# PEER routing on the Vector engine: top-16, candidate and pick steps regrouped into two half-head passes, with later gate steps

A Trainium2 kernel in raw Bass, reviewed for correctness before it was run.

## The reference

~~~python
import jax, jax.numpy as jnp
from jax import lax
import numpy as np
D_MODEL = 1024
BATCH = 1
SEQ = 1024
DEPTH = 1
CHUNK = 64
N_META = 16
HEAD_DIM = 64
SB_HEADS = 8
SWA_HEADS = 8
SWA_KV_HEADS = 2
SWA_GROUP = SWA_HEADS // SWA_KV_HEADS
SB_WIDTH = SB_HEADS * HEAD_DIM
SWA_WIDTH = SWA_HEADS * HEAD_DIM
SWA_KV_WIDTH = SWA_KV_HEADS * HEAD_DIM
MIX_WIDTH = SB_WIDTH + SWA_WIDTH
IN_WIDTH = 3 * SB_WIDTH + SWA_WIDTH + 2 * SWA_KV_WIDTH
IN_SPLITS = (SB_WIDTH, 2 * SB_WIDTH, 3 * SB_WIDTH, 3 * SB_WIDTH + SWA_WIDTH,
             3 * SB_WIDTH + SWA_WIDTH + SWA_KV_WIDTH)
SB_BLOCK = 128
WINDOW = 128
WINDOW_CHUNKS = WINDOW // CHUNK
ROPE_THETA = 10000.0
PEER_HEADS = 8
PEER_N_KEYS = 128
PEER_N_EXPERTS = PEER_N_KEYS * PEER_N_KEYS
PEER_KEY_DIM = 128
PEER_HALF = PEER_KEY_DIM // 2
PEER_TOPK = 16
PEER_TOKEN_BLOCK = 128
RMS_EPS = 1e-6
kernel_name = 'hybrid_stickbreak_swa_sink_peer_block'
def rmsnorm(x, gain):
    xf = x.astype(jnp.float32)
    y = xf * lax.rsqrt(jnp.mean(xf * xf, axis=-1, keepdims=True) + RMS_EPS)
    return (y * gain.astype(jnp.float32)).astype(x.dtype)
def rope(x, pos):
    half = HEAD_DIM // 2
    inv_freq = ROPE_THETA ** (-jnp.arange(half, dtype=jnp.float32) / half)
    ang = pos.astype(jnp.float32)[:, None] * inv_freq[None, :]
    cos = jnp.cos(ang)[None, :, None, :]
    sin = jnp.sin(ang)[None, :, None, :]
    xf = x.astype(jnp.float32)
    x1, x2 = xf[..., :half], xf[..., half:]
    return jnp.concatenate([x1 * cos - x2 * sin, x2 * cos + x1 * sin], axis=-1).astype(x.dtype)
def stick_breaking_attention(q, k, v):
    L = q.shape[2]
    n_blk = -(-L // SB_BLOCK)
    pad = n_blk * SB_BLOCK - L
    padw = ((0, 0), (0, 0), (0, pad), (0, 0))
    q, k, v = jnp.pad(q, padw), jnp.pad(k, padw), jnp.pad(v, padw)
    scale = HEAD_DIM ** -0.5
    outs = []
    for i in range(n_blk):
        kv_len = (i + 1) * SB_BLOCK
        q_i = q[:, :, i * SB_BLOCK:kv_len]
        k_i, v_i = k[:, :, :kv_len], v[:, :, :kv_len]
        z = jnp.einsum('bhqd,bhkd->bhqk', q_i, k_i).astype(jnp.float32) * scale
        t_idx = i * SB_BLOCK + jnp.arange(SB_BLOCK)
        s_idx = jnp.arange(kv_len)
        mask = s_idx[None, :] < t_idx[:, None]
        log_fail = jnp.where(mask, -jax.nn.softplus(z), 0.0)
        later_fail = lax.cumsum(log_fail, axis=3, reverse=True) - log_fail
        w = jnp.where(mask, jnp.exp(jax.nn.log_sigmoid(z) + later_fail), 0.0)
        outs.append(jnp.einsum('bhqk,bhkd->bhqd', w.astype(v.dtype), v_i))
    return jnp.concatenate(outs, axis=2)[:, :, :L]
def _sink_attend(qx, kx, vx, mask, sink):
    s = jnp.einsum('bcqkgd,bcskd->bckgqs', qx, kx).astype(jnp.float32) * (HEAD_DIM ** -0.5)
    s = jnp.where(mask[None, :, None, None, None, :], s, -jnp.inf)
    sk = jnp.broadcast_to(sink[None, None, :, :, None, None], s.shape[:-1] + (1,))
    p = jax.nn.softmax(jnp.concatenate([s, sk], axis=-1), axis=-1)[..., :-1]
    return jnp.einsum('bckgqs,bcskd->bcqkgd', p.astype(vx.dtype), vx)
def sliding_window_sink_attention(q, k, v, sinks):
    B, L = q.shape[0], q.shape[1]
    n_real = L - N_META
    nc = n_real // CHUNK
    n_prev = WINDOW_CHUNKS - 1
    sink = sinks.astype(jnp.float32).reshape(SWA_KV_HEADS, SWA_GROUP)
    qg = q.reshape(B, L, SWA_KV_HEADS, SWA_GROUP, HEAD_DIM)
    o_meta = _sink_attend(qg[:, None, :N_META], k[:, None, :N_META], v[:, None, :N_META],
                          jnp.ones((1, N_META), dtype=bool), sink)
    o_meta = o_meta.reshape(B, N_META, SWA_WIDTH)
    qr = qg[:, N_META:].reshape(B, nc, CHUNK, SWA_KV_HEADS, SWA_GROUP, HEAD_DIM)
    def band(t):
        tc = t[:, N_META:].reshape(B, nc, CHUNK, SWA_KV_HEADS, HEAD_DIM)
        tp = jnp.pad(tc, ((0, 0), (n_prev, 0), (0, 0), (0, 0), (0, 0)))
        win = jnp.concatenate([tp[:, j:j + nc] for j in range(WINDOW_CHUNKS)], axis=2)
        meta = jnp.broadcast_to(t[:, None, :N_META], (B, nc, N_META, SWA_KV_HEADS, HEAD_DIM))
        return jnp.concatenate([meta, win], axis=2)
    offset = jnp.repeat(jnp.arange(WINDOW_CHUNKS) - n_prev, CHUNK)
    valid = (jnp.arange(nc)[:, None] + offset[None, :]) >= 0
    mask = jnp.concatenate([jnp.ones((nc, N_META), dtype=bool), valid], axis=1)
    o_real = _sink_attend(qr, band(k), band(v), mask, sink).reshape(B, n_real, SWA_WIDTH)
    return jnp.concatenate([o_meta, o_real], axis=1)
def hybrid_mixer(h, ln, w_in, sb_norm, swa_norm, sinks, w_out):
    B, L = h.shape[0], h.shape[1]
    xn = rmsnorm(h, ln)
    proj = xn @ w_in
    qa, ka, va, qb, kb, vb = jnp.split(proj, IN_SPLITS, axis=-1)
    heads_a = lambda t: t.reshape(B, L, SB_HEADS, HEAD_DIM).transpose(0, 2, 1, 3)
    o_a = stick_breaking_attention(heads_a(qa), heads_a(ka), heads_a(va))
    o_a = o_a.transpose(0, 2, 1, 3).reshape(B, L, SB_WIDTH)
    pos = jnp.arange(L)
    qb = rope(qb.reshape(B, L, SWA_HEADS, HEAD_DIM), pos)
    kb = rope(kb.reshape(B, L, SWA_KV_HEADS, HEAD_DIM), pos)
    vb = vb.reshape(B, L, SWA_KV_HEADS, HEAD_DIM)
    o_b = sliding_window_sink_attention(qb, kb, vb, sinks)
    o = jnp.concatenate([rmsnorm(o_a, sb_norm), rmsnorm(o_b, swa_norm)], axis=-1)
    return o @ w_out
def peer_ffn(x, w_query, sub_keys, expert_u, expert_v):
    B, S, D = x.shape
    T = B * S
    n_blk = -(-T // PEER_TOKEN_BLOCK)
    t = jnp.pad(x.reshape(T, D), ((0, n_blk * PEER_TOKEN_BLOCK - T), (0, 0)))
    t = t.reshape(n_blk, PEER_TOKEN_BLOCK, D)
    def block(tb):
        q = (tb @ w_query).reshape(PEER_TOKEN_BLOCK, PEER_HEADS, 2, PEER_HALF)
        s = jnp.einsum('thpd,hpnd->thpn', q, sub_keys)
        s1, i1 = lax.top_k(s[:, :, 0], PEER_TOPK)
        s2, i2 = lax.top_k(s[:, :, 1], PEER_TOPK)
        cand_s = (s1[..., :, None] + s2[..., None, :]).reshape(PEER_TOKEN_BLOCK, PEER_HEADS, PEER_TOPK * PEER_TOPK)
        cand_i = (i1[..., :, None] * PEER_N_KEYS + i2[..., None, :]).reshape(PEER_TOKEN_BLOCK, PEER_HEADS, PEER_TOPK * PEER_TOPK)
        top_s, pos = lax.top_k(cand_s, PEER_TOPK)
        idx = jnp.take_along_axis(cand_i, pos, axis=-1)
        g = jax.nn.softmax(top_s.astype(jnp.float32), axis=-1)
        u = expert_u[idx]
        act = jax.nn.gelu(jnp.einsum('thkd,td->thk', u, tb).astype(jnp.float32), approximate=False)
        coef = (g * act).astype(tb.dtype)
        return jnp.einsum('thk,thkd->td', coef, expert_v[idx])
    out = lax.map(block, t).reshape(n_blk * PEER_TOKEN_BLOCK, D)[:T]
    return out.reshape(B, S, D)
def setup_inputs(seed: int = 0) -> dict:
    key = jax.random.key(seed)
    ks = jax.random.split(key, 16)
    f32 = jnp.float32
    nrm = lambda k, shape, s: jax.random.normal(k, shape, f32) * s
    return {
        'x': nrm(ks[0], (BATCH, SEQ, D_MODEL), 1.0),
        'meta_tokens': nrm(ks[1], (N_META, D_MODEL), 1.0),
        'ln_mix': 1.0 + nrm(ks[2], (DEPTH, D_MODEL), 0.02),
        'w_in': nrm(ks[3], (DEPTH, D_MODEL, IN_WIDTH), D_MODEL ** -0.5),
        'sb_out_norm': 1.0 + nrm(ks[4], (DEPTH, SB_WIDTH), 0.02),
        'swa_out_norm': 1.0 + nrm(ks[5], (DEPTH, SWA_WIDTH), 0.02),
        'sinks': nrm(ks[6], (DEPTH, SWA_HEADS), 0.5),
        'w_out': nrm(ks[7], (DEPTH, MIX_WIDTH, D_MODEL), MIX_WIDTH ** -0.5),
        'ln_ffn': 1.0 + nrm(ks[8], (DEPTH, D_MODEL), 0.02),
        'peer_query': nrm(ks[9], (DEPTH, D_MODEL, PEER_HEADS * PEER_KEY_DIM), D_MODEL ** -0.5),
        'peer_sub_keys': nrm(ks[10], (DEPTH, PEER_HEADS, 2, PEER_N_KEYS, PEER_HALF), PEER_HALF ** -0.5),
        'expert_u': nrm(ks[11], (DEPTH, PEER_N_EXPERTS, D_MODEL), D_MODEL ** -0.5),
        'expert_v': nrm(ks[12], (DEPTH, PEER_N_EXPERTS, D_MODEL), 0.1),
        'final_norm': 1.0 + nrm(ks[13], (D_MODEL,), 0.02),
    }
def reference(x, meta_tokens, ln_mix, w_in, sb_out_norm, swa_out_norm, sinks, w_out,
              ln_ffn, peer_query, peer_sub_keys, expert_u, expert_v, final_norm):
    b = x.shape[0]
    meta = jnp.broadcast_to(meta_tokens.astype(x.dtype)[None], (b, N_META, D_MODEL))
    h = jnp.concatenate([meta, x], axis=1)
    for layer in range(DEPTH):
        h = h + hybrid_mixer(h, ln_mix[layer], w_in[layer], sb_out_norm[layer],
                             swa_out_norm[layer], sinks[layer], w_out[layer])
        if layer == DEPTH - 1:
            h = h[:, N_META:]
        h = h + peer_ffn(rmsnorm(h, ln_ffn[layer]), peer_query[layer], peer_sub_keys[layer],
                         expert_u[layer], expert_v[layer])
    return rmsnorm(h, final_norm)
_drawn_inputs = setup_inputs
def setup_inputs(seed=0):
    import zlib
    import numpy as np
    out = dict(_drawn_inputs(seed))
    spreads = {}
    factors = {'sb_out_norm': 17.387,
     'swa_out_norm': 16.875,
     'sinks': 8.0,
     'ln_ffn': 30.244,
     'final_norm': 7.559}
    for name, (base, spread) in spreads.items():
        noise = np.random.default_rng([zlib.crc32(name.encode()), seed]).standard_normal(out[name].shape)
        drawn = base * np.exp(spread * noise) if base else spread * noise
        out[name] = __import__('jax').numpy.asarray(drawn.astype(out[name].dtype))
    for name, factor in factors.items():
        out[name] = (out[name] * factor).astype(out[name].dtype)
    return out
~~~

## The kernel before

This version passed the check below.

Parts that the change does not touch are left out, as marked.

~~~python
from contextlib import ExitStack
import numpy as np
import concourse.bass as bass
from concourse import mybir
F32 = mybir.dt.float32
U32 = mybir.dt.uint32
ALU = mybir.AluOpType
ACT = mybir.ActivationFunctionType
AX = mybir.AxisListType
P = 128
D = 1024
SEQ = 1024
META = 16
HD = 64
HEADS = 8
PAIRS = HEADS // 2
DC = D // P
NT = SEQ // P
L = SEQ + META
QKW = 3 * P
VW = HEADS * HD + P
CHUNK = 64
WIN = META + 3 * CHUNK
PREV = META + CHUNK
KCOLS = META + CHUNK + SEQ
EPS = 1e-6
QSCALE = HD ** -0.5
NKEYS = 128
NEXP = NKEYS * NKEYS
TOPK = 16
PH = 8
K = PH * TOPK
NEG = -1e30
NB = 8
GRP = 2
NG = K // GRP
SEGS = []
# ... lines 38 to 42 left out
NC = _at
UNITS = []
# ... lines 45 to 50 left out
EARLY = [u for u in UNITS if u[1] < 512]
LATE = [u for u in UNITS if u[1] >= 512]
LPAIRS = PAIRS - 1
SPANS = ((0, 512), (512, 512), (SEQ, META))
KEY_BANKS = (2, 3, 6, 7)
AHEAD = 2
ZB = 4
assert len(EARLY) % 2 == 0
LATE_AT = [34 + 5 * _u // 4 for _u in range(len(LATE))]
NL = len(LATE)
HEAD_AT = (0, 2, 4, 5, 7, 9, 10)
LKB = 6
NLADD = sum(u[0] < NT for u in LATE)
# ... lines 64 to 67 left out
SPB = 4
C_ID, C_TRI, C_ONES, C_M01, C_MNEG, C_PERM = (P * i for i in range(6))
C_IOTA = 6 * P
C_WM = C_IOTA + NC
C_GAIN = C_WM + 2 * WIN
C_LNM = C_GAIN + 8
C_ALL = C_LNM + DC
# ... lines 75 to 86 left out
def block_program(nc, x, meta, w_pair, w_v, w_kb, consts, rope_cs, w_out, sinks, ln_ffn, fnorm,
                  w_query, keys_t, experts, out):
    with ExitStack() as ctx:
        def sb(name, words):
            return ctx.enter_context(nc.sbuf_tensor(name, [P, words], F32))
        def sem(name):
            return ctx.enter_context(nc.semaphore(name))
        def scratch(name, shape):
            return nc.dram_tensor(name, shape, F32, kind="Internal").ap()
# ... lines 96 to 103 left out
        ps = ctx.enter_context(nc.psum_tensor("ps", [P, 8, 512], F32))
# ... lines 105 to 139 left out
        (pT_v, ssb_v, sq_v, qT_v, hs, hnn, in_v, topv_v, topi_v, topf_v, cs_v, ci_v,
         lw1_v, tops_v, pos_v, posf_v, idxf, idxn, gn, actv, gel, idxcur, gcur, diag_v) = parts(r_wk, [
             2048, 2048, D, D, D, D, 512 + P + 512, 256, 256, 256, PH * NC, PH * NC,
             512, K, K, K, K, K, K, K, K, K, K, 4 * P])
        pT = pT_v.rearrange("p (a h n) -> p a h n", a=2, h=8)
        s_all = grid(pT_v, 2 * PH)
        ssb = grid(ssb_v[:, 0:HEADS * WIN], HEADS)
        sq = grid(sq_v, 8)
        hnT = grid(sq_v, DC)
        eq_pT, eq_first = grid(pT_v[:, 0:TOPK * NC], TOPK), grid(sq_v[:, 0:TOPK * NC], TOPK)
        qT = grid(qT_v, PH)
        ob = grid(qT_v[:, 0:512], 4)
        qb_v, vown, oa_v = parts(in_v, [512, P, 512])
        qb = grid(qb_v, 4)
        oa = grid(oa_v, 4)
        topv, topf = grid(topv_v, 16), grid(topf_v, 16)
        topi = grid(topi_v.bitcast(U32), 16)
        cs, ci = grid(cs_v, PH), grid(ci_v, PH)
        tops, posf = grid(tops_v, PH), grid(posf_v, PH)
        pos = grid(pos_v.bitcast(U32), PH)
        idxf3, gn3, gcur3 = grid(idxf, PH), grid(gn, PH), grid(gcur, PH)
        idxn_u, idxcur_u = idxn.bitcast(U32), idxcur.bitcast(U32)
        diag = grid(diag_v, 4)
# ... lines 163 to 172 left out
        mx, nmx, se, rs, rden = (small[:, 4 + 8 * i:12 + 8 * i] for i in range(5))
        r2 = small[:, 44:46]
        r3 = small[:, 46:48]
        r4 = small[:, 48:50]
# ... lines 177 to 218 left out
        hnT_done, hnT_kept, qT_done, qT_kept, key_done, key_kept = (
            sem("hnT_done"), sem("hnT_kept"), sem("qT_done"), sem("qT_kept"), sem("key_done"),
            sem("key_kept"))
        gate_in, gate_exp, routed = sem("gate_in"), sem("gate_exp"), sem("routed")
        head_ready, head_in, head_exp = sem("head_ready"), sem("head_in"), sem("head_exp")
        rows_in = [sem(f"rows_in{i}") for i in range(NB)]
# ... lines 225 to 236 left out
        N_SIDE = 4
        block = ctx.enter_context(nc.Block())
        @block.sync
        def _(sp_eng):
# ... lines 241 to 314 left out
            def late_moves(b):
# ... lines 316 to 318 left out
                for i in range(NT + 1):
                    j, m = NT - 1 - i, i % LKB
                    if i == 2:
                        gate(e, "sp", qT_done, PH * b + 2 * PH)
                    if i >= LKB:
                        gate(e, "sp", lw_used, NL * b + 2 * (i - LKB + 1))
# ... lines 325 to 351 left out
        def _(pool):
# ... lines 353 to 362 left out
            def pair(hp, units):
# ... lines 364 to 369 left out
                for u, (j, t0, w, h) in enumerate(units[:adds(units)]):
# ... lines 371 to 374 left out
                    if w > own:
                        i = g.tensor_tensor(acc[:, h, t0 + own:t0 + w], acc[:, h, t0 + own:t0 + w],
                                            sp[:, u % SPB, own:w], ALU.add)
                    i.then_inc(acc_ready, 1)
            with g.Fori(0, LPAIRS) as hp:
                pair(hp, EARLY)
            pair(LPAIRS, UNITS)
            def late_add(b, u):
                j, t0, w, h = LATE[u]
                if j < NT:
# ... lines 385 to 388 left out
                    if w > own:
                        i = g.tensor_tensor(lacc[:, h, c + own:c + w], lacc[:, h, c + own:c + w],
                                            lsp[:, u % 2, own:w], ALU.add)
                    i.then_inc(lacc_ready, 1)
            def gathers_of(b, late=False):
                for k in range(K):
                    if isinstance(b, int):
                        if k % TOPK == 0:
                            gate(pool, "pool", head_ready, k // TOPK + 1)
                    elif k % (K // 2) == 0:
                        gate(pool, "pool", idx_ready, 2 * b + k // (K // 2) + 1)
                    gate(pool, "pool", rows_used, K * b + k + 1)
                    g.indirect_dma_start(uv[:, k % NB, :], None, experts,
                                         bass.IndirectOffsetOnAxis(idxcur_u[:, k:k + 1], 0)
                                         ).then_inc(rows_in[k % NB], 16)
                    if late and k % GRP == GRP - 1:
                        for u in late_units(k // GRP - 6):
                            late_add(b, u)
# ... lines 407 to 412 left out
        def _(act):
# ... lines 414 to 501 left out
            def tile_step(step, t):
                if step == "exp":
                    act.wait_ge(max_ready, t + 1)
                    for h in range(HEADS):
                        a.activation(ssb[:, h, :], ssb[:, h, :], ACT.Exp, bias=nmx[:, h:h + 1],
                                     accum_out=rs[:, h:h + 1])
                    a.activation(se, se, ACT.Exp).then_inc(exp_ready, 1)
                elif step == "pT":
                    for i in range(2):
                        act.wait_ge(pt_done, 4 * t + i + 1)
                        last = a.activation(pT[0:PREV, 0, 4 * i:4 * i + 4, :],
                                            grid(ps[0:PREV, 2 + i, :], 4), ACT.Copy)
                    last.then_inc(pt_kept_a, 1)
                elif step == "ob":
                    act.wait_ge(tile_in, 96 * t + 96)
                    a.activation(sq[:, 0:4, :], oa[:, :, :], ACT.Square)
                    act.wait_ge(ob_done, t + 1)
                    a.activation(sq[:, 4:8, :], grid(ps[:, 6, :], 4), ACT.Square)
                    a.activation(ob[:, :, :], grid(ps[:, 6, :], 4), ACT.Copy).then_inc(ob_ready, 1)
                elif step == "h2sq":
                    act.wait_ge(h2_ready, t + 1)
                    link(a.activation(hnn[:, :], hs[:, :], ACT.Square, accum_out=r3[:, 0:1]))
                    rsqrt_mean(r3[:, 1:2], r3[:, 0:1], D).then_inc(h2_squared, 1)
                elif step == "r2":
                    act.wait_ge(ssq_done, t + 1)
                    rsqrt_mean(r2, ps[:, 7, 0:2], HEADS * HD).then_inc(r2_ready, 1)
                elif step == "hnT":
                    for i in range(2):
                        act.wait_ge(hnT_done, 2 * t + i + 1)
                        a.activation(hnT[:, 4 * i:4 * i + 4, :], grid(ps[:, 2 + i, :], 4), ACT.Copy
                                     ).then_inc(hnT_kept, 1)
                elif step == "qT":
                    for i in range(2):
                        act.wait_ge(qT_done, PH * t + 4 * i + 4)
                        a.activation(qT[:, 4 * i:4 * i + 4, :], grid(ps[:, 4 + i, :], 4), ACT.Copy
                                     ).then_inc(qT_kept, 1)
                elif step == "keys":
                    for i, bank in enumerate(KEY_BANKS):
                        act.wait_ge(key_done, 4 * t + i + 1)
                        a.activation(s_all[:, 4 * i:4 * i + 4, :], grid(ps[:, bank, :], 4), ACT.Copy
                                     ).then_inc(key_kept, 1)
                elif step == "gexp":
                    act.wait_ge(gate_in, t + 1)
                    a.activation(gn, gn, ACT.Exp).then_inc(gate_exp, 1)
            def head_gates(h):
                act.wait_ge(head_in, h + 1)
                a.activation(gn3[:, h, :], gn3[:, h, :], ACT.Exp).then_inc(head_exp, 1)
            at = {7: "exp", 10: "pT", 13: "ob", 15: "r2", 20: "h2sq", 23: "hnT", 32: "qT", 34: "keys", 54: "gexp"}
            for step in at.values():
                if step == "gexp":
                    head_gates(0)
                else:
                    tile_step(step, 0)
                if step == "ob":
                    act.wait_ge(wout_in, 16)
                    for c in range(2 * PAIRS):
                        last = a.activation(wout[:, c, :], wout[:, c, :], ACT.Copy, scale=mixgain[:, c:c + 1])
                    last.then_inc(wout_scaled, 1)
            def experts_of(b, more, late=False):
                for n in range(NG):
                    act.wait_ge(dotted, K * b + GRP * (n + 1))
                    a.activation(gel[:, GRP * n:GRP * n + GRP], actv[:, GRP * n:GRP * n + GRP], ACT.Gelu
                                 ).then_inc(gelu_ready, 1)
                    if isinstance(b, int) and b == 0 and n - 1 in HEAD_AT:
                        head_gates(1 + HEAD_AT.index(n - 1))
                    if more and n in at:
                        tile_step(at[n], b + 1)
                    if late and (late_units(n - 4) or late_units(n - 2)):
                        log_exp_table()
                        for u in late_units(n - 4):
                            late_weights(b, u)
                        for u in late_units(n - 2):
                            late_logs(b, u)
                act.wait_ge(h3_ready, b + 1 + 1)
                link(a.activation(hncur[:, :], h2cur[:, :], ACT.Square, accum_out=r4[:, 0:1]))
                rsqrt_mean(r4[:, 1:2], r4[:, 0:1], D).then_inc(h3_squared, 1)
            own.settle()
            experts_of(0, True, True)
            own.settle()
            with a.Fori(1, LPAIRS) as b:
                experts_of(b, True, True)
                own.settle()
            with a.Fori(LPAIRS, NT - 1) as b:
                experts_of(b, True)
                own.settle()
            experts_of(NT - 1, False)
        @block.vector
        def _(dve):
            v = nc.vector
            own = Own(dve, dve_own)
            link = own.link
            dve.sem_inc(xT_ready, AHEAD)
            dve.sem_inc(q_roped, AHEAD)
            dve.sem_inc(oT_ready, 1)
            dve.sem_inc(routed, 2)
            dve.sem_inc(idx_ready, 2)
            dve.sem_inc(gate_in, 1)
# ... lines 599 to 602 left out
            def polish(r, sums, n):
                rows, w = r.shape
                m, q = (newton[0:rows, w * i:w * i + w] for i in range(2))
                v.tensor_scalar(m, sums, 1.0 / n, EPS, ALU.mult, ALU.add)
                link(v.tensor_tensor(q, r, r, ALU.mult))
                link(v.tensor_tensor(q, q, m, ALU.mult))
                link(v.tensor_scalar(q, q, -0.5, 1.5, ALU.mult, ALU.add))
                link(v.tensor_tensor(r, r, q, ALU.mult))
            def front(n, u, rows):
                dve.wait_ge(squared, n + 1)
                polish(nr[0:rows, u:u + 1], nssq[0:rows, u:u + 1], D)
                v.tensor_scalar(xt[0:rows, u, :], xt[0:rows, u, :], nr[0:rows, u:u + 1], None, ALU.mult
                                ).then_inc(scaled, 1)
            def back(n, u, rows):
# ... lines 617 to 619 left out
                for c in range(0, DC, 4):
                    last = v.tensor_tensor(
                        xTc[:, u, c:c + 4, 0:rows], grid(ps[:, 2 * u + c // 4, :], 4)[:, :, 0:rows],
                        lnmix[:, c:c + 4].unsqueeze(2).to_broadcast([P, 4, rows]), ALU.mult)
                last.then_inc(xT_ready, 1)
            front(0, 0, P)
# ... lines 626 to 637 left out
            def rotate(bank, c0, w):
                cols = slice(c0, c0 + w)
                v.tensor_tensor(ropt[:, cols], ps[:, bank, 0:w], sin[:, cols], ALU.mult)
                link(v.tensor_tensor(ropx[:, cols], ropx[:, cols], cos[:, cols], ALU.mult))
                return v.tensor_tensor(ropx[:, cols], ropx[:, cols], ropt[:, cols], ALU.add)
            for i, (c0, w) in enumerate(SPANS):
                dve.wait_ge(k_turned, i + 1)
                rotate(3 + i, c0, w).then_inc(k_roped, 1)
            own.settle()
            def pair(hp, units):
# ... lines 648 to 651 left out
                def magnitude(u):
# ... lines 653 to 657 left out
                    v.tensor_scalar(az[0:r, u % 2, 0:w].bitcast(U32), ps[0:r, u % ZB, 0:w].bitcast(U32),
                                    0x7FFFFFFF, None, ALU.bitwise_and).then_inc(abs_ready, 1)
                def softplus(u):
                    j, t0, w, h = units[u]
# ... lines 662 to 665 left out
                    i = v.scalar_tensor_tensor(out=sp[0:r, u % SPB, 0:w], in0=ps[0:r, u % ZB, 0:w], scalar=0.0,
                                               in1=az[0:r, u % 2, 0:w], op0=ALU.max, op1=ALU.add)
                    if t0 == P * j:
                        link(i)
                        i = v.tensor_tensor(sp[:, u % SPB, 0:P], sp[:, u % SPB, 0:P], mask01, ALU.mult)
                    i.then_inc(sp_ready, 1)
                for u in range(nu + 1):
# ... lines 673 to 684 left out
            def late_softplus(b, u):
# ... lines 686 to 690 left out
                i = v.scalar_tensor_tensor(out=lsp[0:r, u % 2, 0:w], in0=ps[0:r, 2 + u % ZB, 0:w], scalar=0.0,
                                           in1=laz[0:r, 0:w], op0=ALU.max, op1=ALU.add)
                if t0 == P * j:
                    link(i)
                    i = v.tensor_tensor(lsp[:, u % 2, 0:P], lsp[:, u % 2, 0:P], mask01, ALU.mult)
                i.then_inc(lsp_ready, 1)
            def top16(values, places, scores, rows):
                for row in rows:
                    last = v.max(values[:, row, 0:8], scores[:, row, :])
# ... lines 700 to 706 left out
                for row in rows:
                    last = v.max(values[:, row, 8:16], scores[:, row, :])
                link(last)
                for row in rows:
                    last = v.max_index(places[:, row, 8:16], values[:, row, 8:16], scores[:, row, :])
                link(last)
            dve.wait_ge(side_in, 16 * N_SIDE)
            def tile_step(step, t):
                if step == "mask":
                    dve.wait_ge(score_done, t + 1)
                    m = winmask[:, 0 if isinstance(t, int) and t == 0 else 1, :]
                    for i in range(4):
                        last = v.tensor_tensor(ssb[:, 2 * i:2 * i + 2, :], grid(ps[:, 2 + i, 0:2 * WIN], 2),
                                               m.unsqueeze(1).to_broadcast([P, 2, WIN]), ALU.add)
                    link(last)
                    link(v.tensor_reduce(mx, ssb[:, :, :], AX.X, ALU.max))
                    link(v.tensor_tensor(mx, mx, sinkb[:, :], ALU.max))
                    v.tensor_tensor(se, sinkb[:, :], mx, ALU.subtract)
                    v.tensor_scalar(nmx, mx, -1.0, None, ALU.mult).then_inc(max_ready, 1)
                elif step == "norm":
                    dve.wait_ge(exp_ready, t + 1)
                    link(v.tensor_tensor(rden, rs, se, ALU.add))
                    link(v.reciprocal(rden, rden))
                    v.tensor_tensor(ssb[:, :, :], ssb[:, :, :], rden.unsqueeze(2).to_broadcast([P, HEADS, WIN]),
                                    ALU.mult).then_inc(p_ready, 1)
                elif step == "pT":
                    for i in range(2):
                        dve.wait_ge(pt_done, 4 * t + i + 3)
                        last = v.tensor_copy(pT[:, 1, 4 * i:4 * i + 4, :], grid(ps[:, 4 + i, :], 4))
                    last.then_inc(pt_kept_v, 1)
                elif step == "r2":
                    dve.wait_ge(r2_ready, t + 1)
                    polish(r2, ps[:, 7, 0:2], HEADS * HD)
                elif step == "h2":
                    dve.wait_ge(mix_done, 4 * t + 4)
                    hg = grid(hs, 2)
                    link(v.scalar_tensor_tensor(out=hg, in0=ps[:, 2:4, :], scalar=r2[:, 0:1], in1=hg,
                                                op0=ALU.mult, op1=ALU.add))
                    v.scalar_tensor_tensor(out=hg, in0=ps[:, 4:6, :], scalar=r2[:, 1:2], in1=hg,
                                           op0=ALU.mult, op1=ALU.add).then_inc(h2_ready, 1)
                elif step == "hn":
                    dve.wait_ge(h2_squared, t + 1)
                    polish(r3[:, 1:2], r3[:, 0:1], D)
                    v.scalar_tensor_tensor(out=hnn, in0=hs, scalar=r3[:, 1:2], in1=lnb[:, :],
                                           op0=ALU.mult, op1=ALU.mult).then_inc(hn_ready, 1)
                elif step == "cands":
                    link(v.tensor_copy(topf[:, :, :], topi[:, :, :]))
                    link(v.tensor_scalar(topf[:, 0:PH, :], topf[:, 0:PH, :], float(NKEYS), None, ALU.mult))
                    for both, into in ((topv, cs), (topf, ci)):
                        for a0, na, nb, at in SEGS:
                            last = v.tensor_tensor(
                                into[:, :, at:at + na * nb].rearrange("p h (a b) -> p h a b", a=na),
                                both[:, 0:PH, a0:a0 + na].unsqueeze(3).to_broadcast([P, PH, na, nb]),
                                both[:, PH:2 * PH, 0:nb].unsqueeze(2).to_broadcast([P, PH, na, nb]), ALU.add)
                    link(last)
                elif step == "gate":
                    v.tensor_tensor(gn3, tops[:, :, :], tops[:, :, 0:1].to_broadcast([P, PH, TOPK]),
                                    ALU.subtract).then_inc(gate_in, 1)
                    link(v.tensor_copy(idxn_u, idxf))
                elif step == "routed":
                    dve.wait_ge(gate_exp, t + 1)
                    link(v.tensor_reduce(gsum, gn3, AX.X, ALU.add))
                    link(v.reciprocal(gsum, gsum))
                    v.tensor_tensor(gn3, gn3, gsum.unsqueeze(2).to_broadcast([P, PH, TOPK]), ALU.mult
                                    ).then_inc(routed, 1)
                    v.tensor_copy(idxcur_u[:, 0:K // 2], idxn_u[:, 0:K // 2]).then_inc(idx_ready, 1)
                elif step[0] == "top":
                    if step[1] == 0:
                        gate(dve, "dve", key_kept, 4 * t + 4)
                    top16(topv, topi, s_all, (2 * step[1], 2 * step[1] + 1))
                elif step[0] == "pick":
                    h = step[1]
                    eq = eq_first if isinstance(t, int) and t == 0 else eq_pT
                    top16(tops, pos, cs, (h,))
                    link(v.tensor_copy(posf[:, h, :], pos[:, h, :]))
                    for k in range(TOPK):
                        last = v.scalar_tensor_tensor(out=eq[:, k, :], in0=iota, scalar=posf[:, h, k:k + 1],
                                                      in1=ci[:, h, :], op0=ALU.is_equal, op1=ALU.mult,
                                                      accum_out=idxf3[:, h, k:k + 1])
                    link(last)
            at = {6: "mask", 8: "norm", 11: "pT", 16: "r2", 19: "h2", 21: "hn", 44: "cands", 53: "gate",
                  56: "routed"}
            at.update({36 + i: ("top", i) for i in range(PH)})
            at.update({45 + i: ("pick", i) for i in range(PH)})
            def head_experts(h):
                tile_step(("pick", h), 0)
                v.tensor_copy(idxcur_u[:, TOPK * h:TOPK * h + TOPK], idxf3[:, h, :]).then_inc(head_ready, 1)
                v.tensor_tensor(gn3[:, h, :], tops[:, h, :], tops[:, h, 0:1].to_broadcast([P, TOPK]),
                                ALU.subtract).then_inc(head_in, 1)
            def head_gates(h):
                dve.wait_ge(head_exp, h + 1)
                link(v.tensor_reduce(gsum[:, h:h + 1], gn3[:, h, :], AX.X, ALU.add))
                link(v.reciprocal(gsum[:, h:h + 1], gsum[:, h:h + 1]))
                link(v.tensor_scalar(gcur3[:, h, :], gn3[:, h, :], gsum[:, h:h + 1], None, ALU.mult))
            for n in sorted(at):
                if n < 45:
                    tile_step(at[n], 0)
            head_experts(0)
            link(v.tensor_copy(hncur[:, :], hnn))
            head_gates(0)
            def experts_of(b, more, late=False):
                first = isinstance(b, int) and b == 0
                if not first:
                    v.tensor_copy(idxcur_u[:, K // 2:K], idxn_u[:, K // 2:K]).then_inc(idx_ready, 1)
                    v.tensor_copy(hncur[:, :], hnn)
                    dve.wait_ge(routed, b + 1 + 1)
                    link(v.tensor_copy(gcur, gn))
                for n in range(NG + 1):
                    if n < NG:
                        for k in range(GRP * n, GRP * n + GRP):
                            dve.wait_ge(rows_in[k % NB], (16 * K // NB) * b + 16 * (k // NB + 1))
                            v.tensor_tensor_reduce(uv[:, k % NB, 0:D], uv[:, k % NB, 0:D], hncur[:, :], 1.0, 0.0,
                                                   ALU.mult, ALU.add, actv[:, k:k + 1]).then_inc(dotted, 1)
                    if n == 2:
                        dve.wait_ge(h2_free, b + 1)
                        v.tensor_copy(h2cur[:, :], hs).then_inc(h2_copied, 1)
                    if n > 0:
                        m = n - 1
                        dve.wait_ge(rows_used, K * b + GRP * m + GRP - 4 + NB)
                        dve.wait_ge(gelu_ready, NG * b + m + 1)
                        for k in range(GRP * m, GRP * m + GRP):
                            v.tensor_scalar(diag[:, k % 4, :], ident, gel[:, k:k + 1], gcur[:, k:k + 1],
                                            ALU.mult, ALU.mult).then_inc(diag_ready, 1)
                    if late:
                        for u in late_units(n - 3):
                            late_softplus(b, u)
                        if n == LATE_AT[-1] + 6:
                            dve.wait_ge(lw_used, NL * b + NL)
                            v.tensor_copy(laz, ps[:, 6, :]).then_inc(lo_ready, 1)
                    if first and n in HEAD_AT:
                        head_experts(1 + HEAD_AT.index(n))
                    if first and n - 2 in HEAD_AT:
                        head_gates(1 + HEAD_AT.index(n - 2))
                    if more and n in at:
                        tile_step(at[n], b + 1)
                dve.wait_ge(rows_used, K * b + K + NB)
                hg = h2cur[:, :].rearrange("p (a n) -> p a n", a=2)
                v.tensor_tensor(hg, ps[:, 0:2, :], hg, ALU.add).then_inc(h3_ready, 1)
                dve.wait_ge(h3_squared, b + 1)
                polish(r4[:, 1:2], r4[:, 0:1], D)
                v.scalar_tensor_tensor(out=h2cur[:, :], in0=h2cur[:, :], scalar=r4[:, 1:2], in1=fnb[:, :],
                                       op0=ALU.mult, op1=ALU.mult).then_inc(out_ready, 1)
            own.settle()
            experts_of(0, True, True)
# ... lines 851 to 859 left out
        def _(pe):
# ... lines 861 to 906 left out
            def pair(hp, units):
# ... lines 908 to 922 left out
                def scores(u):
                    j, t0, w, h = units[u]
                    r = P if j < NT else META
                    rows = slice(HD * h, HD * h + HD)
                    gate(pe, "pe", w_ready, ub + (u + 1 if u >= ZB else ZB))
                    t_.matmul(ps[0:r, u % ZB, 0:w], kpair[rows, P * j:P * j + r], qpair[rows, t0:t0 + w],
                              start=True, stop=False, skip_group_check=True).then_inc(z_ready, 1)
                def later(u):
# ... lines 931 to 933 left out
                    last_add = max([p for p in range(min(u, adds(units))) if units[p][3] == h
                                    and units[p][1] < t0 + w and t0 < units[p][1] + units[p][2]] + [-1])
                    gate(pe, "pe", sp_ready, ub + u + 1)
                    if w > own:
                        gate(pe, "pe", acc_ready, ab + last_add + 1)
                    last = t_.matmul(ps[0:r, u % ZB, 0:w], negtri[0:r, 0:r], sp[0:r, u % SPB, 0:w], start=False,
                                     stop=not own and w == own, skip_group_check=True)
                    if own:
                        last = t_.matmul(ps[:, u % ZB, 0:P], ident, maskneg, start=False, stop=w == own,
# ... lines 943 to 947 left out
                def weigh(u):
                    j, t0, w, h = units[u]
                    r = P if j < NT else META
                    first = not any(x[3] == h and x[1] // 512 == t0 // 512 for x in units[:u])
                    gate(pe, "pe", w_ready, ub + u + 1 + ZB)
                    t_.matmul(ps[HD * h:HD * h + HD, 6 + t0 // 512, t0 % 512:t0 % 512 + w],
# ... lines 954 to 969 left out
            def late_scores(b, u):
                j, t0, w, h = LATE[u]
                i, r, c = NT - 1 - j if j < NT else NT, (P if j < NT else META), t0 - 512
                rows = slice(HD * h, HD * h + HD)
                if u == 0:
                    gate(pe, "pe", key_kept, 4 * b + 8)
# ... lines 976 to 983 left out
            def late_later(b, u):
# ... lines 985 to 992 left out
                last = t_.matmul(ps[0:r, bank, 0:w], negtri[0:r, 0:r], lsp[0:r, u % 2, 0:w], start=False,
                                 stop=not own and w == own, skip_group_check=True)
                if own:
                    last = t_.matmul(ps[:, bank, 0:P], ident, maskneg, start=False, stop=w == own,
# ... lines 997 to 1009 left out
            def tile_step(step, t):
                if step == "scores":
                    pe.wait_ge(routed, t + 1)
                    pe.wait_ge(tile_in, 96 * t + 96)
                    for c in range(4):
                        for h in range(2):
                            rows = slice(HD * h, HD * h + HD)
                            last = t_.matmul(ps[:, 2 + 2 * h + c // 2, WIN * (c % 2):WIN * (c % 2) + WIN],
                                             qb[rows, c, :], kbcur[rows, :], start=True, stop=True)
                    last.then_inc(score_done, 1)
                elif step == "pT":
                    pe.wait_ge(p_ready, t + 1)
                    for own, w in ((0, PREV), (1, P)):
                        for i in range(2):
# ... lines 1024 to 1026 left out
                            last.then_inc(pt_done, 1)
                elif step == "pv":
                    pe.wait_ge(pt_kept_a, t + 1)
                    pe.wait_ge(pt_kept_v, t + 1)
                    for h in range(2):
                        cols = slice(HD * h, HD * h + HD)
                        t_.matmul(ps[cols, 6, :], vprev[0:PREV, cols], pT[0:PREV, 0, 4 * h:4 * h + 4, :],
                                  start=True, stop=False)
                        last = t_.matmul(ps[cols, 6, :], vown[:, cols], pT[:, 1, 4 * h:4 * h + 4, :],
                                         start=False, stop=True)
                    last.then_inc(ob_done, 1)
                elif step == "ssq":
                    pe.wait_ge(ob_ready, t + 1)
                    for i in range(8):
                        last = t_.matmul(ps[:, 7, i // 4:i // 4 + 1], sq[:, i, :], onecol, start=i % 4 == 0,
                                         stop=i % 4 == 3)
                    last.then_inc(ssq_done, 1)
                elif step[0] == "mix":
                    i = step[1]
                    pe.wait_ge(wout_scaled, 1)
                    for c in range(4):
                        last = t_.matmul(ps[:, 2 + i, :], (oa, ob)[i // 2][:, c, :],
                                         wout[:, 4 * (i // 2) + c, 512 * (i % 2):512 * (i % 2) + 512],
                                         start=c == 0, stop=c == 3)
                    last.then_inc(mix_done, 1)
                elif step == "hnT":
                    pe.wait_ge(hn_ready, t + 1)
                    for c in range(DC):
                        last = t_.transpose(ps[:, 2 + c // 4, P * (c % 4):P * (c % 4) + P], hnn[:, P * c:P * c + P],
                                            ident)
                        if c % 4 == 3:
                            last.then_inc(hnT_done, 1)
                elif step[0] == "query":
                    h = step[1]
                    if h == 0:
                        pe.wait_ge(wq_in, 16)
                        pe.wait_ge(hnT_kept, 2 * t + 2)
                    for c in range(DC):
                        last = t_.matmul(ps[:, 4 + h // 4, P * (h % 4):P * (h % 4) + P], wq[:, c, P * h:P * h + P],
                                         hnT[:, c, :], start=c == 0, stop=c == DC - 1)
                    last.then_inc(qT_done, 1)
                elif step == "keys":
                    pe.wait_ge(qT_kept, 2 * t + 2)
                    for i, bank in enumerate(KEY_BANKS):
                        rows = slice(HD * (i // 2), HD * (i // 2) + HD)
                        for h in range(4):
                            last = t_.matmul(ps[:, bank, P * h:P * h + P], qT[rows, 4 * (i % 2) + h, :],
                                             keysT[rows, 4 * (i % 2) + h, :], start=True, stop=True)
                        last.then_inc(key_done, 1)
            at = {4: "scores", 9: "pT", 12: "pv", 13: "ssq", 22: "hnT", 33: "keys"}
            at.update({14 + i: ("mix", i) for i in range(4)})
            at.update({24 + i: ("query", i) for i in range(PH)})
            for n in sorted(at):
                tile_step(at[n], 0)
            def experts_of(b, more, late=False):
                for n in range(NG):
                    for k in range(GRP * n, GRP * n + GRP):
# ... lines 1084 to 1090 left out
                        last.then_inc(rows_used, 1)
                    if more and n in at:
                        tile_step(at[n], b + 1)
                    if late:
                        for u in late_units(n - 2):
# ... lines 1096 to 1105 left out
def constants():
    f = np.float32
    s, t = np.arange(P)[:, None], np.arange(P)[None, :]
    c = np.zeros((P, C_ALL), f)
    c[:, C_ID:C_ID + P] = s == t
# ... lines 1111 to 1115 left out
    c[:, C_IOTA:C_IOTA + NC] = np.arange(NC)
    part = np.concatenate([[0] * META, [1] * CHUNK, [2] * CHUNK, [3] * CHUNK])[None, :]
    chunk = s // CHUNK
    seen = (part == 0) | (part == 1 + chunk) | (part == 2 + chunk)
# ... lines 1120 to 1122 left out
def rope_table():
# ... lines 1124 to 1127 left out
    angle = (position[None, :] * np.tile(freq, P // half)[:, None]).astype(f)
    sign = np.where(np.arange(P) % HD < half, f(-1), f(1))[:, None]
    return np.concatenate([np.cos(angle), sign * np.sin(angle)], axis=1).astype(f)
def kernel(x, meta_tokens, ln_mix, w_in, sb_out_norm, swa_out_norm, sinks, w_out, ln_ffn, peer_query,
# ... lines 1132 to 1147 left out
    consts[:, C_LNM:C_LNM + DC] = np.asarray(ln_mix)[0].reshape(DC, P).T
    keys_t = np.asarray(peer_sub_keys)[0].transpose(1, 3, 0, 2).reshape(P, PH, NKEYS)
    given = [
        ("x", np.asarray(x)[0]), ("meta", np.asarray(meta_tokens)), ("w_pair", w_pair),
# ... lines 1152 to 1159 left out
    for name, array in given:
        arrays["in_" + name] = np.ascontiguousarray(array)
        args.append(nc.dram_tensor("in_" + name, array.shape, F32, kind="ExternalInput").ap())
    out = nc.dram_tensor("result", (SEQ, D), F32, kind="ExternalOutput").ap()
# ... lines 1164 to 1167 left out
~~~

## The change

The change spreads the routing work of the next token tile more evenly over the expert loop. Candidate building is split into two groups of four heads, and each `top` step now handles both key halves of one head. Picks for heads 0–3 can then alternate with the `top` steps of heads 4–7. The gate, its exponential and the `routed` step move a few trips later to follow the last pick.

~~~diff
--- before.py
+++ after.py
@@ -545,9 +545,9 @@
                     a.activation(gn, gn, ACT.Exp).then_inc(gate_exp, 1)
             def head_gates(h):
                 act.wait_ge(head_in, h + 1)
                 a.activation(gn3[:, h, :], gn3[:, h, :], ACT.Exp).then_inc(head_exp, 1)
-            at = {7: "exp", 10: "pT", 13: "ob", 15: "r2", 20: "h2sq", 23: "hnT", 32: "qT", 34: "keys", 54: "gexp"}
+            at = {7: "exp", 10: "pT", 13: "ob", 15: "r2", 20: "h2sq", 23: "hnT", 32: "qT", 34: "keys", 58: "gexp"}
             for step in at.values():
                 if step == "gexp":
                     head_gates(0)
                 else:
@@ -748,17 +748,20 @@
                     dve.wait_ge(h2_squared, t + 1)
                     polish(r3[:, 1:2], r3[:, 0:1], D)
                     v.scalar_tensor_tensor(out=hnn, in0=hs, scalar=r3[:, 1:2], in1=lnb[:, :],
                                            op0=ALU.mult, op1=ALU.mult).then_inc(hn_ready, 1)
-                elif step == "cands":
-                    link(v.tensor_copy(topf[:, :, :], topi[:, :, :]))
-                    link(v.tensor_scalar(topf[:, 0:PH, :], topf[:, 0:PH, :], float(NKEYS), None, ALU.mult))
+                elif step[0] == "cands":
+                    heads = slice(4 * step[1], 4 * step[1] + 4)
+                    second = slice(PH + 4 * step[1], PH + 4 * step[1] + 4)
+                    v.tensor_copy(topf[:, second, :], topi[:, second, :])
+                    link(v.tensor_copy(topf[:, heads, :], topi[:, heads, :]))
+                    link(v.tensor_scalar(topf[:, heads, :], topf[:, heads, :], float(NKEYS), None, ALU.mult))
                     for both, into in ((topv, cs), (topf, ci)):
                         for a0, na, nb, at in SEGS:
                             last = v.tensor_tensor(
-                                into[:, :, at:at + na * nb].rearrange("p h (a b) -> p h a b", a=na),
-                                both[:, 0:PH, a0:a0 + na].unsqueeze(3).to_broadcast([P, PH, na, nb]),
-                                both[:, PH:2 * PH, 0:nb].unsqueeze(2).to_broadcast([P, PH, na, nb]), ALU.add)
+                                into[:, heads, at:at + na * nb].rearrange("p h (a b) -> p h a b", a=na),
+                                both[:, heads, a0:a0 + na].unsqueeze(3).to_broadcast([P, 4, na, nb]),
+                                both[:, second, 0:nb].unsqueeze(2).to_broadcast([P, 4, na, nb]), ALU.add)
                     link(last)
                 elif step == "gate":
                     v.tensor_tensor(gn3, tops[:, :, :], tops[:, :, 0:1].to_broadcast([P, PH, TOPK]),
                                     ALU.subtract).then_inc(gate_in, 1)
@@ -772,9 +775,9 @@
                     v.tensor_copy(idxcur_u[:, 0:K // 2], idxn_u[:, 0:K // 2]).then_inc(idx_ready, 1)
                 elif step[0] == "top":
                     if step[1] == 0:
                         gate(dve, "dve", key_kept, 4 * t + 4)
-                    top16(topv, topi, s_all, (2 * step[1], 2 * step[1] + 1))
+                    top16(topv, topi, s_all, (step[1], PH + step[1]))
                 elif step[0] == "pick":
                     h = step[1]
                     eq = eq_first if isinstance(t, int) and t == 0 else eq_pT
                     top16(tops, pos, cs, (h,))
@@ -783,12 +786,13 @@
                         last = v.scalar_tensor_tensor(out=eq[:, k, :], in0=iota, scalar=posf[:, h, k:k + 1],
                                                       in1=ci[:, h, :], op0=ALU.is_equal, op1=ALU.mult,
                                                       accum_out=idxf3[:, h, k:k + 1])
                     link(last)
-            at = {6: "mask", 8: "norm", 11: "pT", 16: "r2", 19: "h2", 21: "hn", 44: "cands", 53: "gate",
-                  56: "routed"}
-            at.update({36 + i: ("top", i) for i in range(PH)})
-            at.update({45 + i: ("pick", i) for i in range(PH)})
+            at = {6: "mask", 8: "norm", 11: "pT", 16: "r2", 19: "h2", 21: "hn", 40: ("cands", 0),
+                  49: ("cands", 1), 57: "gate", 59: "routed"}
+            for h in range(4):
+                at.update({36 + h: ("top", h), 41 + 2 * h: ("pick", h), 42 + 2 * h: ("top", 4 + h),
+                           50 + 2 * h: ("pick", 4 + h)})
             def head_experts(h):
                 tile_step(("pick", h), 0)
                 v.tensor_copy(idxcur_u[:, TOPK * h:TOPK * h + TOPK], idxf3[:, h, :]).then_inc(head_ready, 1)
                 v.tensor_tensor(gn3[:, h, :], tops[:, h, :], tops[:, h, 0:1].to_broadcast([P, TOPK]),
@@ -798,9 +802,9 @@
                 link(v.tensor_reduce(gsum[:, h:h + 1], gn3[:, h, :], AX.X, ALU.add))
                 link(v.reciprocal(gsum[:, h:h + 1], gsum[:, h:h + 1]))
                 link(v.tensor_scalar(gcur3[:, h, :], gn3[:, h, :], gsum[:, h:h + 1], None, ALU.mult))
             for n in sorted(at):
-                if n < 45:
+                if at[n][0] != "pick" and at[n] not in ("gate", "routed"):
                     tile_step(at[n], 0)
             head_experts(0)
             link(v.tensor_copy(hncur[:, :], hnn))
             head_gates(0)
~~~

## The check

The check is the build for the chip, then a run in the instruction-level simulator with its race detector on. The run must end, and the outputs must be finite and agree with the reference within bounds. The ways it can end:

A. it passes
B. a data race: two accesses to the same memory (SBUF, PSUM or DRAM) that nothing orders, a PSUM bank conflict among them
C. a semaphore race: a wait that different increments can meet, or an increment or clear that is not ordered with a wait and can change what the wait sees
D. deadlock or hang: instructions wait on each other for ever, whether the build finds the cycle, the simulator stops, or the run times out
E. NaN or inf turns up in an output or on the way
F. wrong values: finite, but they differ from the reference by more than the check allows
G. a read of memory that was never written or still holds another tile's data, or an access out of bounds
H. the build refuses the kernel: no space, an operand or instruction that the hardware rules do not allow, or a check of the builder such as low-precision accumulation
I. the chip stops the program with an error

## The review, before the run

**Buffer lifetimes in `r_wk` (highest risk).** `s_all = grid(pT_v, 2 * PH)` holds the 16 score rows of 128 words, so row r occupies words 128r to 128r+127. `eq_pT` is `grid(pT_v[:, 0:TOPK * NC], TOPK)`, which starts at word 0 of the same storage. Every pick with t ≥ 1 uses it as elementwise output: `out=eq[:, k, :]`.

The old schedule ran `top` at 36–43, `cands` at 44 and the first pick at 45. All score rows were dead before `eq_pT` was written.

The new schedule puts pick 0 at 41 and `("top", 4)` at 42. At 41, rows 0–3 and 8–11 have been consumed, while rows 4–7 and 12–15 are still live.

`NC` is in a part left out. An exact top 16 over two sorted lists needs every pair with (a+1)(b+1) ≤ 16, which is 50 pairs, so `NC` is at least 50. `eq_first` fits in the 1024 words of `sq_v`, so `NC` is at most 64. Pick 0 therefore writes words 0 to at least 799. That covers rows 4 and 5 fully and at least part of row 6; only `NC` ≤ 32 would spare row 4.

`top16(topv, topi, s_all, (step[1], PH + step[1]))` for heads 4–6 then reads pick output instead of first-half scores. That output is zeros plus one expert number per `k`, up to 16383. The first-half keys of those heads are arbitrary and their gates are dominated by expert numbers. Nothing reloads the rows in between.

Tile 0 escapes. Its prologue runs every `top` and `cands` before `head_experts(0)`, and its picks use `eq_first` in `sq_v`. Tile 1 is already affected, because `t = b + 1 = 1` selects `eq_pT`.

**Would it show as a race?** The writer and reader are both Vector instructions, and pick ends in `link(last)`. The Trainium skill's VectorE page says a same-engine read-after-write needs a semaphore; `link` provides that order. The scalar engine's writes to `s_all` precede `top` 0 through `gate(dve, "dve", key_kept, 4 * t + 4)`. The overwrite is fully ordered, so the race detector has nothing to report.

**NaN or bad indices.** The foreign values are finite. `max_index` still searches 128 columns, so indices stay in 0–127 and expert numbers below 16384. The gate subtracts its maximum before Exp. Gathers stay in bounds and outputs stay finite.

**Size of the error.** Up to three or four of eight heads choose wrong experts in seven of eight tiles. With `ln_ffn` scaled by about 30, the expert term is a substantial part of the residual, so rounding tolerance cannot hide this.

**Step table.** The keys 36–39, 40, 41–48, 49, 50/52/54/56, 57 and 59 do not collide. Each `cands` half follows its four `top` steps, and each pick follows its `cands`. The prologue filter keeps both `cands` tuples and drops picks, gate and routed.

**Row mapping.** The `keys` step puts first halves in rows 0–7 and second halves in rows 8–15, so `(h, PH + h)` is correct. The `heads` and `second` slices and the `[P, 4, na, nb]` broadcasts match.

**Unlinked copy.** The `second` copy is followed by a linked copy on the same engine. This is the file's existing pattern of linking only the last instruction.

**Semaphores.** Each tile after tile 0 still makes one increment each of `gate_in`, `gate_exp`, `routed` and the first-half `idx_ready`. ACT waits at 58 for the increment made at Vector trip 57. Vector waits at 59 for ACT trip 58, whose `dotted` input was issued at Vector trip 58. No cycle forms.

**Index buffer.** At trip 59 Vector has received rows through k = 119. The first half of `idxcur` is therefore free to overwrite.

**PSUM.** No PSUM access is added or moved.

**Least trusted place.** `eq_pT` over `s_all` once picks 0–3 run between `top` 4–7.

Chances: A 3%, B 2%, C 1%, D 1%, E 1%, F 90%, G 1%, H 1%, I 0%.

Forecast: F

## The result

The version gave wrong values.

~~~text
output 0 (1, 1024, 1024): relative error 2.365e-01 (under 2e-2 is asked for); farthest at (0, 873, 268): -13.130793571472168 for 9.015188217163086
~~~

## The repair

A later version passed the same check. Against the failing version:

~~~diff
--- before.py
+++ after.py
@@ -140,19 +140,22 @@
         (pT_v, ssb_v, sq_v, qT_v, hs, hnn, in_v, topv_v, topi_v, topf_v, cs_v, ci_v,
          lw1_v, tops_v, pos_v, posf_v, idxf, idxn, gn, actv, gel, idxcur, gcur, diag_v) = parts(r_wk, [
              2048, 2048, D, D, D, D, 512 + P + 512, 256, 256, 256, PH * NC, PH * NC,
              512, K, K, K, K, K, K, K, K, K, K, 4 * P])
         pT = pT_v.rearrange("p (a h n) -> p a h n", a=2, h=8)
         s_all = grid(pT_v, 2 * PH)
         ssb = grid(ssb_v[:, 0:HEADS * WIN], HEADS)
         sq = grid(sq_v, 8)
         hnT = grid(sq_v, DC)
-        eq_pT, eq_first = grid(pT_v[:, 0:TOPK * NC], TOPK), grid(sq_v[:, 0:TOPK * NC], TOPK)
+        half = TOPK // 2 * NC
+        eq_pT, eq_first = (
+            [grid(view[:, at:at + half], TOPK // 2) for at in (0, step)]
+            for view, step in ((pT_v, PH * NKEYS), (sq_v, half)))
         qT = grid(qT_v, PH)
         ob = grid(qT_v[:, 0:512], 4)
         qb_v, vown, oa_v = parts(in_v, [512, P, 512])
         qb = grid(qb_v, 4)
         oa = grid(oa_v, 4)
         topv, topf = grid(topv_v, 16), grid(topf_v, 16)
         topi = grid(topi_v.bitcast(U32), 16)
         cs, ci = grid(cs_v, PH), grid(ci_v, PH)
         tops, posf = grid(tops_v, PH), grid(posf_v, PH)
@@ -777,19 +780,19 @@
                     if step[1] == 0:
                         gate(dve, "dve", key_kept, 4 * t + 4)
                     top16(topv, topi, s_all, (step[1], PH + step[1]))
                 elif step[0] == "pick":
                     h = step[1]
                     eq = eq_first if isinstance(t, int) and t == 0 else eq_pT
                     top16(tops, pos, cs, (h,))
                     link(v.tensor_copy(posf[:, h, :], pos[:, h, :]))
                     for k in range(TOPK):
-                        last = v.scalar_tensor_tensor(out=eq[:, k, :], in0=iota, scalar=posf[:, h, k:k + 1],
+                        last = v.scalar_tensor_tensor(out=eq[2 * k // TOPK][:, k % (TOPK // 2), :], in0=iota, scalar=posf[:, h, k:k + 1],
                                                       in1=ci[:, h, :], op0=ALU.is_equal, op1=ALU.mult,
                                                       accum_out=idxf3[:, h, k:k + 1])
                     link(last)
             at = {6: "mask", 8: "norm", 11: "pT", 16: "r2", 19: "h2", 21: "hn", 40: ("cands", 0),
                   49: ("cands", 1), 57: "gate", 59: "routed"}
             for h in range(4):
                 at.update({36 + h: ("top", h), 41 + 2 * h: ("pick", h), 42 + 2 * h: ("top", 4 + h),
                            50 + 2 * h: ("pick", 4 + h)})
             def head_experts(h):
~~~

## Which parts matter

Each of these was run through the same check:

- only the part of the repair at lines 786 to 786 (from `last = v.scalar_tensor_tensor(out=eq[:, k, :], in0=iota, scalar=posf[:`) of the failing version: was refused by the build ("IndexError: too many indices for AP: access pattern is 2-dimensional, but 3 were indexed /   line 588, in block_program: @block.vector /   line 808, in _: head_experts(0)")

## Why

**The fault.** Two of the views that share the storage `pT_v` matter here. The scores are `s_all = grid(pT_v, 2 * PH)`: 16 rows of 128 words, with first-half keys in rows 0–7 and second-half keys in rows 8–15. The elementwise output of the pick step is `eq_pT`, the view `grid(pT_v[:, 0:TOPK * NC], TOPK)`, which is contiguous from word 0. Only the accumulated `idxf3` is wanted, but the instruction still writes `out=eq[:, k, :]`.

The old step table ran all `top` steps at trips 36–43 and the first pick at 45, so every score row was dead by then. The change places `41 + 2 * h: ("pick", h)` before `42 + 2 * h: ("top", 4 + h)`. At trip 41, rows 0–3 and 8–11 have been read. Rows 4–7 and 12–15 have not.

**The arithmetic.** The definition of `NC` is left out. An exact top 16 over two sorted lists needs 50 pairs, and `eq_first` fits 16 × `NC` words into the 1024 of `sq_v`. `NC` therefore lies between 50 and 64, and a pick writes words 0 to at least 799. Row 4 (512–639) and row 5 (640–767) are covered whole. Row 6 (768–895) loses at least 32 columns. Row 7 is reached only if `NC` exceeds 56.

The later `top` steps for those heads then rank zeros and expert numbers as first-half scores, and the chosen experts are wrong. The values are finite and the indices stay in range. Each write and read is on the Vector engine in code order, with `link(last)` between, so no race, NaN or bounds error comes first. The run ends with relative error 2.365e-01.

Tile 0 escapes: its prologue finishes every `top` before `head_experts(0)`, and its picks use `sq_v`. The farthest element is at row 873, which is in tile 6 (873 // 128), one of the tiles that use `eq_pT`.

**The repair.** It cuts the output into two pieces of `half = TOPK // 2 * NC` words. For `pT_v` they start at 0 and at `PH * NKEYS` = 1024. With `NC` at most 64, each piece is at most 512 words, so they lie within rows 0–3 and rows 8–11. Those are the rows whose `top` steps are done by trip 39. The overlap with live rows is gone, so this cures the fault.

The pick line then sends `k` 0–7 to the first piece and 8–15 to the second, by `eq[2 * k // TOPK]` and `k % (TOPK // 2)`. The split of `eq_first` in `sq_v`, at 0 and `half`, covers the same words as before. It exists so that both names have the same list form, and it plays no part in the cure.

The part run shows that the pick line cannot stand alone. With `eq` still a single view, `eq[...]` drops a dimension and the build stops with "too many indices for AP", at the first use in `head_experts(0)`. The new views without the pick line were not run.

The repair leaves the interleaved step table, the two `cands` halves, the row pairing in `top` and the later gate trips as the change made them. The repaired version passed, so none of these is a separate fault under this check.

**Not settled.** The exact `NC`, and so whether row 7 was hit, is not shown. Nor is the share of the error that comes from each head.

## On a chip

Yes, a chip would also give wrong results: the program itself, in order and on one engine, overwrites scores it has yet to read, so nothing depends on the checker. This rests on the code; no chip run is shown.

## The review in hindsight

The review named the cause and the right letter. The deciding step was to lay both views of `pT_v` out in words and compare them with the new trips: pick 0 at 41 against `("top", 4)` at 42, with rows 4–7 still live. It bounded the left-out `NC` from the 50 pairs needed and from `eq_first` fitting `sq_v`, which was enough to show rows 4 and 5 fully covered.

It also asked why no other failure would show first. The writes are ordered by `link(last)`, the values are finite and the indices bounded, which left wrong values. Its clearing of the step table, row mapping, semaphores and index buffer agrees with the repaired version passing with those parts unchanged. No real flaw stands out.

## What to carry to other kernels

When steps are interleaved that used to run one after another, list every view of each shared buffer with its word range and check which parts are still live at each new trip. Include outputs written only as a by-product of an accumulating instruction, since they overwrite memory like any other. An ordered overwrite on one engine raises no race report; here it showed only as wrong values. A first tile that uses another buffer or a separate prologue can be right while the later tiles are wrong, so trace a steady-state tile too.
